# A change to a kernel

A Trainium2 kernel in raw Bass. Each change is traced through the code before it is run; then its result is given, and at the end why.

## The inputs

From the reference program:

~~~python
D_MODEL = 1024
BATCH = 1
SEQ = 512
DEPTH = 2
MEM_LEN = 256
Q_BLOCK = 128
NSA_Q_BLOCK = 32
N_BUCKETS = 32
MAX_DISTANCE = 128
RMS_EPS = 1e-6
ROPE_THETA = 10000.0
NEG_INF = -1e30
D_FF = 2816
A_HEADS = 8
A_KV = 2
A_GRP = A_HEADS // A_KV
A_DH = 64
CMP_LEN = 32
CMP_STRIDE = 16
SLC_LEN = 64
SLC_TOP = 16
WIN = 512
FORCE_BONUS = 1e3
B_HEADS = 8
B_DH = 64
IDX_HEADS = 8
IDX_DH = 32
IDX_TOPK_MAX = 256
C_HEADS = 8
C_Q_RANK = 256
C_KV_RANK = 128
C_DN = 64
C_DR = 32
C_DV = 64
D_HEADS = 4
D_DH = 64
D_DV = 128
X_HEADS = 4
X_DH = 128
N_BIAS_HEADS = A_HEADS + B_HEADS + D_HEADS
EV_SIZES = (A_HEADS * A_DH, 6 * A_KV * A_DH, 3 * A_HEADS,
            B_HEADS * B_DH, B_DH, B_DH, IDX_HEADS * IDX_DH, IDX_DH, IDX_HEADS)
EV_IN = sum(EV_SIZES)
EV_OUT = A_HEADS * A_DH + B_HEADS * B_DH
OD_SIZES = (C_Q_RANK, C_KV_RANK, C_DR, D_HEADS * 2 * D_DH, D_HEADS * 2 * D_DH, D_HEADS * D_DV)
OD_IN = sum(OD_SIZES)
OD_OUT = C_HEADS * C_DV + D_HEADS * D_DV
~~~

The reference program's inputs, by name, type and shape:

~~~text
x: float32 [1, 512, 1024]
mem: float32 [1, 256, 1024]
rel_bias_table: float32 [32, 20]
norm_pre: float32 [2, 4, 1024]
norm_post: float32 [2, 4, 1024]
mem_norm: float32 [2, 1024]
ffn_wg: float32 [2, 2, 1024, 2816]
ffn_wu: float32 [2, 2, 1024, 2816]
ffn_wd: float32 [2, 2, 2816, 1024]
ev_w_in: float32 [1, 1024, 2240]
ev_cmp_pe: float32 [1, 2, 32, 64]
ev_cmp_w: float32 [1, 2, 32, 64, 64]
ev_w_out: float32 [1, 1024, 1024]
od_w_in: float32 [1, 1024, 1952]
od_q_norm: float32 [1, 256]
od_kv_norm: float32 [1, 128]
od_w_uq: float32 [1, 256, 768]
od_w_ukv: float32 [1, 128, 1024]
od_lambda: float32 [1, 4, 64]
od_subln: float32 [1, 128]
od_w_out: float32 [1, 1024, 1024]
xa_wq: float32 [2, 1024, 512]
xa_wkv: float32 [2, 1024, 1024]
xa_wo: float32 [2, 512, 1024]
~~~

## The kernel

This version passes the check below. Parts that the changes do not touch are left out, as marked.

~~~python
import math
import numpy as np
import concourse.bass as bass
from concourse import mybir
F32, F32R, BF16, I32 = mybir.dt.float32, mybir.dt.float32r, mybir.dt.bfloat16, mybir.dt.int32
ACT, ALU = mybir.ActivationFunctionType, mybir.AluOpType
P = 128
D, T, MEM, DFF, DEPTH = 1024, 512, 256, 2816, 2
KC = D // P
NT = T // P
MT = MEM // P
FC = DFF // P
# ... lines 13 to 16 left out
CMP_LEN, CMP_STRIDE = 32, 16
N_CMP = (T - CMP_LEN) // CMP_STRIDE + 1
GC = 32
DN, DR, DV = 64, 32, 128
EPS = 1e-6
NEG = -1e30
TAKEN = -3e38
LAM_INIT = 0.8 - 0.6 * math.exp(-0.3)
LINE = T + P - 1
LINE_BYTES = 128
RSQRT_SEED = float(0x5F340000)
NEWTON_A, NEWTON_B, HALLEY = 1.5254416, -0.5250442, 0.375
# ... lines 29 to 34 stand in the diff
IDX_RING = 4
K_ORDER = (0, 2, 1, 3)
SCALE_AT, TURN_AT, OUT_AT = 3, 4, 6
DOWN_TILES = (8, 7, 7)
EV_IN, OD_IN = 19, 16
IQ, IK, VG, KB, QB, KCMP, VCMP, KS, VS, KW, VW, QA = 0, 2, 3, 4, 5, 9, 10, 11, 12, 13, 14, 15
CQ, CKV, KR, DQ, DK, DVT = 0, 2, 3, 4, 8, 12
C_ID, C_CAUSAL, C_ROPE, C_END = 0, P, P + T, P + 3 * T
G_PRE, G_POST, G_MEM, G_Q, G_KV, G_SUB = 0, 64, 128, 144, 146, 147
G_END = 148
def plan():
    units, chunks, u, c = {}, {}, 0, 0
    def add(name, nu, nc_):
# ... lines 48 to 50 left out
    def ffn(n):
        add(f"up{n}", 2 * FC, 2 * FC)
        add(f"down{n}", 3 * KC, KC)
    def cross(n):
        add(f"xkv{n}", 2 * X_HEADS, 2 * X_HEADS)
        add(f"xq{n}", X_HEADS, X_HEADS)
        add(f"xo{n}", KC // 2, KC)
    ffn(0)
    add("ev_in", EV_IN, EV_IN)
    add("ev_out", KC, KC)
# ... lines 61 to 63 left out
    add("od_in", OD_IN, OD_IN)
    add("uq", 2, C_HEADS)
    add("ukv", 1, 4)
    add("od_out", KC, KC)
# ... lines 68 to 80 left out
def build(nc, a):
# ... lines 82 to 102 left out
    h_hi = keep.put("h_hi", [P, KC, T], F32R)
    h_lo = keep.put("h_lo", [P, KC, T], F32R)
    y_ffn = Region(at_h).put("y_ffn", [P, KC, T], F32)
    r_sb = keep.put("r_tok", [P, T], F32)
    sq = [keep.put(f"sq{j}", [P, T], F32) for j in range(2)]
    sq_sum = keep.put("sq_sum", [P, T], F32)
    step = [keep.put(f"step{j}", [P, T], F32) for j in range(2)]
    gains = keep.put("gains", [P, G_END], F32)
    ident = keep.put("ident", [P, P], F32)
    ident_bf = keep.put("ident_bf", [P, P], BF16)
    columns = keep.put("columns", [P, 3], F32)
    ones, zero = columns[:, 0:1], columns[:, 1:2]
    row_ok = columns[:, 2:3]
# ... lines 116 to 119 left out
    coef = keep.put("coef", [P, 8, 2], F32)
# ... lines 121 to 201 left out
    bank = [nc.alloc_psum_tensor(f"bank{b}", [P, 512], F32) for b in range(8)]
    B_STAT, B_RT = 4, 5
# ... lines 204 to 224 left out
    def post_buf(s, c):
        return (step[0], step[1], sq[0], sq[1])[c - 4] if len(HALVED[s]) > 1 else sq[1]
    B_S = [(0, 1, 2) if n == 3 else (0, 1, 2, 5) for n in range(5)]
    sems = {}
    def sem(name):
        sems.setdefault(name, nc.alloc_semaphore(name))
        return sems[name]
# ... lines 232 to 234 left out
    split_done = sem("split_done")
    unit_done = sem("unit_done")
# ... lines 237 to 241 left out
    sq_done = sem("sq_done")
    sq_added = sem("sq_added")
    pre_added = sem("pre_added")
# ... lines 245 to 248 left out
    x_done = sem("x_done")
# ... lines 250 to 253 left out
    hi_done = sem("hi_done")
    lo_done = sem("lo_done")
# ... lines 256 to 281 left out
    q_nope = sem("q_nope")
    mla_chunk = sem("mla_chunk")
    pool_rope = sem("pool_rope")
    rope_added = sem("rope_added")
    mla_ready = sem("mla_ready")
    diff_out = sem("diff_out")
    sub_sq = sem("sub_sq")
    sub_turned = sem("sub_turned")
    sub_normed = sem("sub_normed")
# ... lines 291 to 296 stand in the diff
    aux_in = sem("aux_in")
    out_done = sem("out_done")
    ones_set = sem("ones_set")
    AUX = {"ev": 48, "mem0": 64, "od": 96, "mem1": 112}
    SQ = {}
    n_sq = n_stat = n_rs = n_rt = n_cp = 0
    for kind, k in [("pre", 0), ("post", 1), ("pre", 1), ("mem", 0), ("post", 2), ("pre", 2), ("post", 3), ("pre", 3),
                    ("post", 4), ("pre", 4), ("post", 5), ("pre", 5), ("cq", 0), ("ckv", 0), ("sub", 0), ("mem", 1),
                    ("post", 6), ("pre", 6), ("post", 7), ("pre", 7), ("post", 8)]:
        SQ[kind, k] = dict(sq=n_sq, stat=n_stat, rs=n_rs, rt=n_rt, cp=n_cp)
# ... lines 307 to 320 left out
    X0 = {s: sum((2 * KC if k in HALVED else KC) for k in range(1, s)) for s in range(9)}
# ... lines 322 to 340 left out
    def kind_of(job):
# ... lines 342 to 345 left out
        s = dict(blocks=i + 1, rows=P, w=w, mask=None, k_lo=None, scale=-DH ** -0.5)
        s.update(opens=True, closes=True, turns=True)
# ... lines 348 to 373 left out
        elif kind == "mla":
            s.update(q=mla_q[0:DN + DR, h, q], k=mla_k[0:DN + DR, h, 0:w], scale=-(DN + DR) ** -0.5,
                     v=[mla_v[:, j, P * (h // 2):P * (h // 2) + P] for j in range(i + 1)],
                     parts=[(0, w, od_causal[:, off:off + w], None)], strip=None, out=(h, slice(0, P), q))
        else:
            s.update(q=xq[:, h, q], k=xkv[:, h, :], scale=-P ** -0.5, w=MEM, blocks=MT,
                     v=[xv[:, h, j, :] for j in range(MT)], parts=[(0, MEM, zero[:, 0:1].to_broadcast([P, MEM]), None)],
# ... lines 381 to 409 left out
    def up_ready(engine, unit, k):
        if k < 3:
            engine.wait_ge(mla_chunk, 3 * unit + k + 1)
        else:
            engine.wait_ge(unit_done, UNIT["uq"] + unit + 1)
    def k_rows(n):
        e = DH * (n % 2)
        return ev[e:e + DH, (KS, KW)[n // 2], :]
    def q_head(g):
        chunk, e = q_chunk(g), DH * (g % 2)
        other = DH - e
        return ev[e:e + DH, chunk, :], q_st[g % 4][e:e + DH, :], q_st[g % 4][other:other + DH, :]
# ... lines 422 to 430 stand in the diff
                sp.dma_start(x[:, c, :], a["x"][:, c, :]).then_inc(x_in[c], 16)
            def stream(u0, n, source, first=0, cols=KC * P):
                for k in range(first, n):
                    if (n - k) % R == 0:
                        break
                    if u0 + k >= R:
                        sp.wait_ge(split_done, u0 + k - R + 1)
                    load((u0 + k) % R, source(k), cols)
# ... lines 439 to 441 left out
                with sp.Fori(0, loops) as i:
                    for b in range(R):
                        sp.wait_ge(split_done, R * i + u0 + k + b - R + 1)
                        load((u0 + k + b) % R, source(R * i + k + b), cols)
            def ffn(f):
                first = 0
                if f == 0:
                    for k in range(R):
# ... lines 450 to 455 stand in the diff
                with sp.Fori(0, KC // R) as i:
                    for b in range(3 * R):
                        n, part = b // 3, b % 3
                        at, t = P * sum(DOWN_TILES[:part]), P * DOWN_TILES[part]
                        sp.wait_ge(split_done, 3 * R * i + u0 + b - R + 1)
                        load((u0 + b) % R, a["w_down"][f, R * i + n][:, at:at + t], t)
            ffn(0)
            stream(UNIT["ev_in"], EV_IN, lambda k: a["w_ev_in"][k])
# ... lines 464 to 476 left out
            for half, t in enumerate(HALF):
                for c in range(0, KC, 2):
                    sp.wait_ge(x_done, X0[8] + KC * half + c + 2)
                    sp.dma_start(a["out"][:, c:c + 2, t], x[:, c:c + 2, t]).then_inc(out_done, 16)
            sp.wait_ge(out_done, 16 * KC)
            sp.wait_ge(lines_out, 32)
        @block.gpsimd
        def _(pool):
            pool.memset(ones[:], 1.0).then_inc(ones_set, 1)
            pool.memset(zero[:], 0.0).then_inc(ones_set, 1)
            pool.memset(table[:], NEG).then_inc(ones_set, 1)
            def split(j, cols, u, loaded, free):
                pool.wait_ge(raw_loaded[j], loaded)
                if free is not None:
                    pool.wait_ge(unit_done, free)
                pool.sem_inc(slot_taken, 1)
                pool.tensor_scalar(w_hi[j][:, 0:cols], raw[j][:, 0:cols], 1.0, 0.0, ALU.mult, ALU.add).then_inc(hi_split, 1)
                pool.wait_ge(hi_split, u + 1)
                pool.tensor_tensor(w_lo[j][:, 0:cols], raw[j][:, 0:cols], w_hi[j][:, 0:cols].bitcast(F32),
                                   ALU.subtract).then_inc(split_done, 1)
# ... lines 497 to 509 left out
            def pre_norm(s):
                for c in range(1, KC):
                    pool.wait_ge(sq_done, SQ["pre", s]["sq"] + c + 1)
                    if c > 1:
                        pool.wait_ge(pre_added, PRE_ADD[s] + c - 1)
                    pool.tensor_tensor(sq_sum[:], sq_sum[:], pre_square(s, c), ALU.add).then_inc(pre_added, 1)
            def pre_norm_halves(s):
                n = PRE_ADD[s]
                for half, last in enumerate((KC - 1, POOL_LAST)):
                    total = sq_sum[:, HALF[half]]
                    for c in range(1, last + 1):
                        pool.wait_ge(sq_done, SQ["pre", s]["sq"] + KC * half + c + 1)
                        if c > 1:
                            pool.wait_ge(pre_added, n)
                        pool.tensor_tensor(total, total, sq_slot(KC * half + c), ALU.add).then_inc(pre_added, 1)
# ... lines 525 to 540 left out
            def q_parts(k0, k1):
# ... lines 542 to 544 left out
                for k in range(k0, k1):
# ... lines 546 to 552 left out
                    pool.tensor_scalar(hi, src, 1.0, 0.0, ALU.mult, ALU.add).then_inc(q_hi_done, 1)
                    pool.wait_ge(q_hi_done, k + 1)
                    pool.tensor_tensor(lo, src, hi.bitcast(F32), ALU.subtract).then_inc(q_lo_done, 1)
                    pool.wait_ge(q_lo_done, k + 1)
            def cmp_tokens(n):
# ... lines 558 to 566 left out
                pool.tensor_tensor(cmp_x[DH * odd:DH * odd + DH, kv, :, g, :], blocks, pe_, ALU.add).then_inc(cmp_x_done, 1)
                pool.wait_ge(cmp_x_done, n + 1)
            def k_low():
                for k, n in enumerate(K_ORDER):
                    pool.wait_ge(k_hi_done, 2 * n + 2)
                    e = slice(DH * (n % 2), DH * (n % 2) + DH)
                    for half in range(2):
                        pool.tensor_tensor(k_st[n][1][DH * half:DH * half + DH, :], k_rows(n),
                                           k_st[n][0][e, :].bitcast(F32), ALU.subtract).then_inc(k_lo_pool, 1)
                        pool.wait_ge(k_lo_pool, 2 * k + half + 1)
            def kb_low():
                pool.wait_ge(k_hi_done, 9)
                pool.tensor_tensor(k_st[4][1][:], ev[:, KB, :], k_st[4][0][:].bitcast(F32), ALU.subtract).then_inc(k_lo_pool, 1)
                pool.wait_ge(k_lo_pool, 9)
            def even_projection():
# ... lines 582 to 584 left out
                for k in range(R, EV_IN):
                    straight(UNIT["ev_in"] + k)
                    if k >= EV_IN - 4:
                        pool.wait_ge(split_done, UNIT["ev_in"] + k + 1)
# ... lines 589 to 597 left out
            for n in range(2):
                if n == 1:
# ... lines 600 to 604 left out
                    pool.wait_ge(split_done, UNIT["ukv"] + 1)
                    pool.wait_ge(chunk_out, CHUNK["uq"] + 2)
                    for k in range(4):
                        rows = slice(DR * k, DR * k + DR)
                        pool.tensor_tensor(mla_q[DN:DN + DR, k, :], rope_x[0][rows, :], rope_x[1][rows, :],
                                           ALU.add).then_inc(pool_rope, 1)
# ... lines 611 to 617 left out
        def _(pe):
            def product(b, j, tile, hi, lo, first, last, n=T, at=0):
                w, out = slice(P * tile, P * tile + P), bank[b][:, at:at + n]
                pe.matmul(out, w_hi[j][:, w], hi, start=first, stop=False)
                pe.matmul(out, w_hi[j][:, w], lo, start=False, stop=False)
                return pe.matmul(out, w_lo[j][:, w], hi, start=False, stop=last)
            def chunk_of_unit(u, c, j, b, hi, lo, n=T):
                pe.wait_ge(split_done, u + 1)
# ... lines 626 to 628 left out
                mm.then_inc(unit_done, 1)
# ... lines 630 to 651 left out
            def half_sums(s, half):
                key, first = ("post", s), HALVED[s][0]
                pe.wait_ge(sq_added, ADD[key] + first - 1)
                pe.wait_ge(sq_done, SQ[key]["sq"] + first + (half + 1) * len(HALVED[s]) - half)
# ... lines 656 to 671 left out
            def post_norm(s, fill=None):
# ... lines 673 to 676 left out
                sums(sq_sum, NT, True, False)
                pe.wait_ge(sq_done, SQ[key]["sq"] + KC)
                sums(sq[1], NT, False, True).then_inc(stat_done, 1)
# ... lines 680 to 682 left out
            def spare_unit(name):
                u, c0 = UNIT[name] + R, CHUNK[name]
                pe.wait_ge(split_done, u + 1)
                pe.wait_ge(chunk_out, c0)
                for c in range(KC):
                    mm = product(bank_of(name, R), u % R, c, h_hi[:, c, :], h_lo[:, c, :], c == 0, c == KC - 1)
                mm.then_inc(unit_done, 1)
            def pre_norm(s, name):
                key, u0, c0 = ("pre", s), UNIT[name], CHUNK[name]
                for t in range(2 * KC + LAG[-1]):
                    for k in range(R):
                        i = t - LAG[k]
                        if not 0 <= i < 2 * KC:
                            continue
                        half, c = divmod(i, KC)
                        if k == 0:
                            pe.wait_ge(hi_done, SPLIT[f"pre{s}"] + i + 1)
                            pe.wait_ge(lo_done, SPLIT[f"pre{s}"] + i + 1)
                        if i == 0:
                            pe.wait_ge(split_done, u0 + k + 1)
                            pe.wait_ge(chunk_out, c0 if len(HALVED[s]) == 1 and k >= 2 else c0 - R + k + 1)
                        mm = product((c0 + k) % R, (u0 + k) % R, c, h_hi[:, c, HALF[half]], h_lo[:, c, HALF[half]],
                                     c == 0, c == KC - 1, T // 2, T // 2 * half)
                        if i == 2 * KC - 1:
                            mm.then_inc(unit_done, 1)
                    if t == 1:
                        half_sums(s, 1)
                    if t == 6:
                        turn_half(s, 1)
                    if t == 2 * KC:
                        pe.wait_ge(pre_added, PRE_ADD[s + 1])
                        sums(sq_sum, NT, True, False)
                        pe.wait_ge(sq_done, SQ[key]["sq"] + 2 * KC)
                        for c in range(POOL_LAST + 1, KC):
                            for j in range(2):
                                mm = pe.matmul(bank[B_STAT][:, 2 + j:3 + j], sq_slot(KC + c)[:, P * j:P * j + P], ones[:],
                                               start=False, stop=c == KC - 1, skip_group_check=True)
                        mm.then_inc(stat_done, 1)
                turn_r(key, NT)
                spare_unit(name)
            def pre_norm_by_halves(s, name):
                key, u0, c0 = ("pre", s), UNIT[name], CHUNK[name]
                for half in range(2):
                    for k in range(R):
                        if half == 0:
                            pe.wait_ge(split_done, u0 + k + 1)
                            pe.wait_ge(chunk_out, c0 + k - R + 1)
                        for c in range(4 * half, 4 * half + 4):
                            pe.wait_ge(lo_done, SPLIT[f"pre{s}"] + c + 1)
                            mm = product((c0 + k) % R, (u0 + k) % R, c, h_hi[:, c, :], h_lo[:, c, :], c == 0, c == KC - 1)
                        if half:
                            mm.then_inc(unit_done, 1)
                            if k == 1:
                                pe.wait_ge(pre_added, PRE_ADD[s + 1])
                                sums(sq_sum, NT, True, True).then_inc(stat_done, 1)
# ... lines 738 to 758 stand in the diff
            def ffn(s, f):
                if s:
                    pre_norm(s, f"up{f}")
                else:
                    first_pre_norm()
                chunks(f"up{f}", 2 * FC, R + 1, h_hi, h_lo)
                name = f"down{f}"
                u0, c0 = UNIT[name], CHUNK[name]
                for n in range(KC - 1):
                    for part, tiles in enumerate(DOWN_TILES):
                        u, k0 = u0 + 3 * n + part, sum(DOWN_TILES[:part])
                        pe.wait_ge(split_done, u + 1)
# ... lines 771 to 774 left out
                        for k in range(k0, k0 + tiles):
                            mm = product(bank_of(name, n), u % R, k - k0, act_hi[:, k, :], act_lo[:, k, :],
                                         k == 0, k == FC - 1)
                        mm.then_inc(unit_done, 1)
                for half, t in enumerate(HALF):
                    pe.wait_ge(chunk_out, c0 + (KC - 1 if half else KC - R))
                    for part, tiles in enumerate(DOWN_TILES):
                        u, k0 = u0 + 3 * (KC - 1) + part, sum(DOWN_TILES[:part])
                        pe.wait_ge(split_done, u + 1)
                        for k in range(k0, k0 + tiles):
                            mm = product(bank_of(name, KC - 1, half), u % R, k - k0, act_hi[:, k, t], act_lo[:, k, t], k == 0, k == FC - 1,
# ... lines 786 to 788 left out
                            if half == 1 and k == k0 + tiles - 1:
                                mm.then_inc(unit_done, 1)
# ... lines 791 to 797 left out
            def turn_rows(key, k, src, tiles):
                n = TURN[key] + k
                for i in range(tiles):
                    mm = pe.transpose(bank[B_T[n % 2]][:, P * i:P * i + P], src[:, P * i:P * i + P], ident[:])
                mm.then_inc(turned, 1)
            def attention(phase, hooks={}):
# ... lines 804 to 806 left out
                def logit(s):
# ... lines 808 to 813 left out
                    if phase == 2 and s == 3:
                        pe.wait_ge(lo_done, SPLIT["ckv"] + 1)
# ... lines 816 to 843 left out
                def output(s):
# ... lines 845 to 850 left out
                    if chunk >= 2 and info["opens"] and tokens.start == 0 and features.start == 0:
                        if phase == 2:
                            pe.wait_ge(sub_sq, chunk - 1)
                        else:
                            pe.wait_ge(lo_done, SPLIT[OUT_KEY[phase]] + chunk - 1)
# ... lines 856 to 870 left out
            def out_projection(name, s, mem):
# ... lines 872 to 880 left out
                def fill(share):
                    if share == 0:
                        pe.wait_ge(lo_done, SPLIT[f"mem{mem}"] + KC)
# ... lines 884 to 888 left out
            def even_mixer(s):
                pre_norm(s, "ev_in")
                c0 = CHUNK["ev_in"]
                def half_chunk(c, part):
                    u, b = UNIT["ev_in"] + c, c0 + c
                    if part == 0:
                        pe.wait_ge(split_done, u + 1)
# ... lines 896 to 898 left out
                    if part:
                        mm.then_inc(unit_done, 1)
# ... lines 901 to 938 left out
                pe.wait_ge(lo_done, SPLIT["ev_o"] + KC)
                out_projection("ev_out", s, 0)
            def cross(s, n):
# ... lines 942 to 951 left out
                pe.wait_ge(lo_done, SPLIT[f"xo{n}"] + X_HEADS)
                for c in range(R):
                    pe.wait_ge(split_done, u0 + c // 2 + 1)
# ... lines 955 to 958 left out
                    if c % 2:
                        mm.then_inc(unit_done, 1)
                for half, t in enumerate(HALF):
                    for c in range(R, KC):
                        pe.wait_ge(split_done, u0 + c // 2 + 1)
# ... lines 964 to 969 left out
                        mm.then_inc(half_done if half == 0 or c % 2 == 0 else unit_done, 1)
# ... lines 971 to 974 left out
            def odd_mixer(s):
# ... lines 976 to 978 left out
                pe.wait_ge(sq_done, SQ["cq", 0]["sq"] + 2)
                sums(sq[0], NT, True, False)
                sums(sq[1], NT, False, True).then_inc(stat_done, 1)
                chunks("od_in", 12, 8, h_hi, h_lo)
                turn_r(("cq", 0), NT)
                pe.wait_ge(sq_done, SQ["ckv", 0]["sq"] + 1)
                sums(sq[0], NT, True, True).then_inc(stat_done, 1)
# ... lines 986 to 996 left out
                for h in range(D_HEADS):
                    for i in range(NT):
                        n = NT * h + i
                        mm = pe.matmul(bank[B_STAT][:, n:n + 1], diff_sq[:, h, P * i:P * i + P], ones[:],
# ... lines 1001 to 1004 left out
                pe.wait_ge(lo_done, SPLIT["ckv"] + 1)
                def up_queries(unit):
                    pe.wait_ge(split_done, uq + unit + 1)
                    for m_ in range(4):
                        for k in range(2):
                            mm = product((c0 + m_) % R, (uq + unit) % R, 2 * m_ + k, cq_hi[:, k, :], cq_lo[:, k, :],
                                         k == 0, k == 1)
                        mm.then_inc(*((mla_chunk, 1) if m_ < 3 else (unit_done, 1)))
                up_queries(0)
                pe.wait_ge(split_done, ukv + 1)
# ... lines 1015 to 1025 left out
                for m_ in range(4):
                    mm = product((c0 + m_) % R, jv, m_, ckv_hi[:], ckv_lo[:], True, True)
                    mm.then_inc(*((mla_chunk, 1) if m_ < 3 else (unit_done, 1)))
# ... lines 1029 to 1033 left out
                def turn_sub(h):
                    if h:
                        pe.wait_ge(sub_normed, h)
                    for i in range(NT):
                        r = rs[:, 3, NT * h + i:NT * h + i + 1].to_broadcast([P, P])
                        mm = pe.transpose(bank[B_RT][:, P * i:P * i + P], r, ident[:])
                    mm.then_inc(sub_turned, 1)
                attention(3, {SUB_AT * (h + 1): lambda h=h: turn_sub(h) for h in range(D_HEADS)})
                pe.wait_ge(lo_done, SPLIT["od_o"] + C_HEADS)
# ... lines 1043 to 1055 left out
            cross(6, 1)
            ffn(7, 3)
        @block.scalar
        def _(act):
            def pre_norm_parts(s):
                def square(c):
                    ring = len(pre_ring(s))
                    if c > ring:
# ... lines 1064 to 1076 stand in the diff
                    if i == 5:
                        act.wait_ge(stat_done, SQ["post", s]["stat"] + 2)
                    if half and c >= 2:
                        act.wait_ge(pre_added, PRE_ADD[s] + c - 1)
                    act.activation(sq_slot(i), x[:, c, HALF[half]], ACT.Square).then_inc(sq_done, 1)
                for i in range(2 * KC):
                    half, c = divmod(i, KC)
                    t, g = HALF[half], G_PRE + KC * s + c
                    if i == (3 if len(HALVED[s]) == 1 else 1):
                        last_half(s, name, y, KC - 1)
                    act.wait_ge(x_done, X0[s] + i + 1)
                    act.activation(hi_copy, x[:, c, t], ACT.Copy, scale=gains[:, g:g + 1]).then_inc(hi_copied, 1)
                    act.activation(h_hi[:, c, t], x[:, c, t], ACT.Copy, scale=gains[:, g:g + 1]).then_inc(hi_done, 1)
                    square(i)
                pre_norm_r(s)
            def first_half(s, name, y, c):
                src = bank[bank_of(name, c)][:, HALF[0]]
                act.wait_ge(half_done, HALF0[s] + c - HALVED[s][0] + 1)
                act.activation(post_buf(s, c)[:, HALF[0]], src, ACT.Square).then_inc(sq_done, 1)
                act.activation(y[:, c, HALF[0]], src, ACT.Copy).then_inc(half_copied, 1)
            def last_half(s, name, y, c):
                src = bank[bank_of(name, c, 1)][:, HALF[1]]
                if c % 2:
                    act.wait_ge(unit_done, UNIT[name] + (3 * KC if len(HALVED[s]) == 1 else c // 2 + 1))
                else:
                    act.wait_ge(half_done, HALF0[s] + 4 + (c - 4) // 2 + 1)
                act.activation(post_buf(s, c)[:, HALF[1]], src, ACT.Square).then_inc(last_sq if c == KC - 1 else sq_done, 1)
                act.activation(y[:, c, HALF[1]], src, ACT.Copy).then_inc(chunk_out, 1)
            def pre_norm_r(s):
                act.wait_ge(r_turned, SQ["pre", s]["rt"] + 1)
                act.activation(r_sb[:], bank[B_RT][:], ACT.Copy).then_inc(r_copied, 1)
            def pre_norm(s):
                pre_norm_parts(s)
                pre_norm_r(s)
            def squares(s, name, y, n0=0, n1=KC):
                key = ("post", s)
                last_unit = UNIT[name] + LAST_UNITS[name.rstrip("0123")]
                for c in range(n0, n1):
                    src = y[:, c, :]
                    if c == KC - 1:
                        act.wait_ge(unit_done, last_unit)
# ... lines 1118 to 1122 left out
                    act.activation((sq_sum if c == 0 else sq[c % 2])[:], src, ACT.Square).then_inc(sq_done, 1)
# ... lines 1124 to 1143 left out
            def copy_rows(key, k, dst, tiles):
# ... lines 1145 to 1147 left out
                act.activation(dst, src, ACT.Copy).then_inc(rows_done, 1)
# ... lines 1149 to 1160 left out
            def attention(phase, hooks={}):
# ... lines 1162 to 1180 left out
                def copy(s):
# ... lines 1182 to 1189 left out
                    act.activation(probTs[t % N_PROBT][0:info["rows"], 0:w], bank[B_T[t % 2]][0:info["rows"], 0:w],
                                   ACT.Copy).then_inc(probT_copied, 1)
                def output_leaves(s):
# ... lines 1193 to 1195 left out
                    if phase == 2:
                        act.activation(diff_o[:, f, :], src[:], ACT.Copy).then_inc(diff_out, 1)
                        act.activation(diff_sq[:, f, :], src[:], ACT.Square).then_inc(sub_sq, 1)
                    else:
                        rows, chunk = out_rows(phase, f)
                        act.activation(h_hi[rows, chunk, :], src[rows, :], ACT.Copy).then_inc(hi_done, 1)
# ... lines 1202 to 1210 left out
            def memory(n, split_key):
                act.wait_ge(lo_done, SPLIT[split_key] + KC)
                act.dma_start(mem_sb[:], a["mem"]).then_inc(aux_in, 16)
                act.wait_ge(aux_in, AUX[f"mem{n}"])
                for c in range(KC):
                    g = G_MEM + KC * n + c
                    act.activation(mem_hi[:, c, :], mem_sb[:, c, :], ACT.Copy, scale=gains[:, g:g + 1]).then_inc(hi_done, 1)
                    if c >= 3:
                        act.wait_ge(sq_added, ADD["mem", n] + c - 2)
                    act.activation((mem_sum if c == 0 else mem_sq[c % 2])[:], mem_sb[:, c, :],
                                   ACT.Square).then_inc(sq_done, 1)
            def memory_r(n):
                act.wait_ge(r_turned, SQ["mem", n]["rt"] + 1)
                act.activation(r_mem[:], bank[B_RT][:, 0:MEM], ACT.Copy).then_inc(r_copied, 1)
            def even_mixer(s):
# ... lines 1226 to 1228 left out
                act.dma_start(ev_causal[:], a["consts"][:, C_CAUSAL:C_CAUSAL + T]).then_inc(aux_in, 16)
# ... lines 1230 to 1234 left out
                act.activation(gates[:], ev_v[:, 2, :, DH:DH + 3 * A_HEADS], ACT.Exp, scale=-1.0).then_inc(gate_exp, 1)
# ... lines 1236 to 1243 left out
                def k_high(n):
                    for half in range(2):
                        act.activation(k_st[n][0][DH * half:DH * half + DH, :], k_rows(n), ACT.Copy).then_inc(k_hi_done, 1)
# ... lines 1247 to 1254 left out
                act.activation(k_st[4][0][:], ev[:, KB, :], ACT.Copy).then_inc(k_hi_done, 1)
# ... lines 1256 to 1261 left out
                for g in range(2):
                    act.activation(kc[DH * g:DH * g + DH, GC * g:GC * g + N_CMP], bank[4][0:DH, N_CMP * g:N_CMP * g + N_CMP],
                                   ACT.Copy).then_inc(rows_done, 1)
                act.wait_ge(cmp_done, 2)
                act.activation(vcT[:], bank[5][0:DH, 0:2 * N_CMP], ACT.Copy).then_inc(rows_done, 1)
                act.wait_ge(cmp_done, 3)
                for g in range(2):
                    cols = slice(DH * g, DH * g + DH)
                    act.activation(vc[GC * g:GC * g + N_CMP, cols], bank[4][0:N_CMP, P + DH * g:P + DH * g + DH],
                                   ACT.Copy).then_inc(rows_done, 1)
# ... lines 1272 to 1276 left out
            def cross(s, n):
                pre_norm(s)
# ... lines 1279 to 1282 left out
            def odd_mixer(s):
# ... lines 1284 to 1286 left out
                for k in range(2):
                    act.wait_ge(chunk_out, c0 + CQ + k + 1)
                    act.activation(sq[k][:], od[:, CQ + k, :], ACT.Square).then_inc(sq_done, 1)
                act.wait_ge(stat_done, SQ["cq", 0]["stat"] + 1)
                act.activation(sq[0][:], od[:, CKV, :], ACT.Square).then_inc(sq_done, 1)
                for k in range(2):
                    act.wait_ge(mla_ready, k + 1)
                    act.activation(cq_hi[:, k, :], od[:, CQ + k, :], ACT.Copy).then_inc(hi_done, 1)
# ... lines 1295 to 1297 left out
                act.activation(ckv_hi[:], od[:, CKV, :], ACT.Copy).then_inc(hi_done, 1)
                attention(2)
                act.wait_ge(logit_done, JOB0[3])
                act.dma_start(rope_t[:], a["consts"][:, C_ROPE:C_END].rearrange("p (k t) -> p k t", k=2)).then_inc(aux_in, 16)
                act.dma_start(od_causal[:], a["consts"][:, C_CAUSAL:C_CAUSAL + T]).then_inc(aux_in, 16)
                b0 = CHUNK["uq"]
                for k in range(4):
                    up_ready(act, 1, k)
                    src = bank[(b0 + k) % R]
                    act.activation(mla_q[0:DN, 2 * k, :], src[0:DN, :], ACT.Copy).then_inc(q_nope, 1)
                    act.activation(mla_q[0:DN, 2 * k + 1, :], src[DN:P, :], ACT.Copy).then_inc(chunk_out, 1)
                act.wait_ge(krope_done, 1)
                for i in range(NT):
                    act.activation(mla_v[:, i, :], bank[4 + i][:], ACT.Copy).then_inc(q_nope, 1)
                for k in range(4):
                    up_ready(act, 2, k)
                    act.activation(mla_k[0:DN, 2 * k, :], bank[(b0 + k) % R][0:DN, :], ACT.Copy).then_inc(q_nope, 1)
                def sub_high(h):
                    act.wait_ge(sub_normed, h + 1)
                    act.activation(h_hi[:, 4 + h, :], diff_o[:, h, :], ACT.Copy).then_inc(sub_hi, 1)
                attention(3, hooks={SUB_AT * (h + 1) + 2: lambda h=h: sub_high(h) for h in range(D_HEADS)})
                act.wait_ge(sub_lo, D_HEADS)
                memory(1, "od_o")
                squares(s + 1, "od_out", od_y, 0, 5)
# ... lines 1322 to 1332 stand in the diff
            act.wait_ge(rows_done, 2)
            act.dma_start(lines_dram, lines[:]).then_inc(lines_out, 16)
# ... lines 1335 to 1340 stand in the diff
            act.dma_start(line_rows, rows).then_inc(lines_out, 16)
            ffn(0, 0)
            even_mixer(1)
            cross(2, 0)
            ffn(3, 1, ("xo0", x_y))
            ffn(4, 2, ("down1", y_ffn))
            odd_mixer(5)
            cross(6, 1)
            ffn(7, 3, ("xo1", x_y))
        @block.vector
        def _(dve):
# ... lines 1352 to 1357 left out
            def rsqrt_op(k, d, at=0, w=NT):
                y0, y1, t_sb, y = (rs[:, j, at:at + w] for j in range(4))
                stat = bank[B_STAT][:, at:at + w]
                value, part, t = (bank[B_STAT][:, 64 + 16 * j + at:64 + 16 * j + at + w] for j in range(3))
                if k not in (0, 7):
                    dve.wait_ge(dve_done, rs_at[0])
                if k == 0:
                    ins = dve.tensor_scalar(value, stat, 1.0 / d, EPS, ALU.mult, ALU.add)
                elif k == 1:
                    ins = dve.tensor_scalar(y0.bitcast(I32), value.bitcast(I32), -0.5, RSQRT_SEED, ALU.mult, ALU.add)
                elif k == 2:
                    ins = dve.scalar_tensor_tensor(part, value, HALLEY * NEWTON_B, y0, ALU.mult, ALU.mult)
                elif k == 3:
                    ins = dve.tensor_tensor(t, part, y0, ALU.mult)
                elif k == 4:
                    ins = dve.scalar_tensor_tensor(y1, t, HALLEY * NEWTON_A, y0, ALU.add, ALU.mult)
                elif k == 5:
                    ins = dve.scalar_tensor_tensor(part, value, HALLEY ** -2, y1, ALU.mult, ALU.mult)
                elif k == 6:
                    ins = dve.tensor_tensor(t, part, y1, ALU.mult)
                elif k == 7:
                    ins = dve.tensor_tensor(t_sb, part, y1, ALU.mult)
                elif k == 8:
                    ins = dve.scalar_tensor_tensor(part, t, -10.0 / 3.0, t_sb, ALU.add, ALU.mult)
                else:
                    dve.scalar_tensor_tensor(y, part, 5.0, y1, ALU.add, ALU.mult).then_inc(rsqrt_done, 1)
# ... lines 1384 to 1391 left out
            def pre_norm(s, c):
                g = G_PRE + KC * s + c
                dve.wait_ge(hi_done, SPLIT[f"pre{s}"] + c + 1)
                dve.scalar_tensor_tensor(h_lo[:, c, :], x[:, c, :], gains[:, g:g + 1], h_hi[:, c, :].bitcast(F32),
                                         ALU.mult, ALU.subtract).then_inc(lo_done, 1)
# ... lines 1397 to 1399 left out
            def seam(s, y, mem=None):
                rsqrt(("post", s), NT, D)
                dve.wait_ge(r_turned, SQ["post", s]["rt"] + 1)
                def scaled(c):
                    g = G_POST + KC * (s - 1) + c
                    if c >= 2:
                        dve.wait_ge(x_done, X0[s] + c - 1)
                    dve.scalar_tensor_tensor(bank[B_STEP[c % 2]][:], y[:, c, :], gains[:, g:g + 1], bank[B_RT][:],
                                             ALU.mult, ALU.mult).then_inc(dve_done, 1)
                    n_small[0] += 1
                scaled(0)
                for c in range(KC):
                    dve.wait_ge(dve_done, n_small[0])
                    dve.tensor_tensor(x[:, c, :], x[:, c, :], bank[B_STEP[c % 2]][:], ALU.add).then_inc(x_done, 1)
# ... lines 1414 to 1422 left out
            def seam_halves(s, name, y):
# ... lines 1424 to 1434 left out
                def scaled(i):
# ... lines 1436 to 1443 left out
                    dve.scalar_tensor_tensor(scaled_y[i % 2], y[:, c, t], gains[:, g:g + 1], r_half[half],
                                             ALU.mult, ALU.mult).then_inc(dve_done, 1)
                    n_small[0] += 1
                def add(i):
# ... lines 1448 to 1450 left out
                    dve.tensor_tensor(x[:, c, t], x[:, c, t], scaled_y[i % 2], ALU.add).then_inc(x_done, 1)
                def low(i):
# ... lines 1453 to 1455 left out
                    dve.scalar_tensor_tensor(h_lo[:, c, t], x[:, c, t], gains[:, g:g + 1], hi_copy.bitcast(F32),
                                             ALU.mult, ALU.subtract).then_inc(lo_done, 1)
# ... lines 1458 to 1469 left out
            def leave(name, c, unit, dst, r):
                dve.wait_ge(unit_done, UNIT[name] + unit)
                b = bank_of(name, c)
                dve.tensor_tensor(dst, bank[b][:, 0:r.shape[-1]], r, ALU.mult).then_inc(chunk_out, 1)
            def add_square(s, c):
                key = ("post", s)
                dve.wait_ge(sq_done, SQ[key]["sq"] + c + 1)
                if c > 1:
                    dve.wait_ge(sq_added, ADD[key] + c - 1)
                dve.tensor_tensor(sq_sum[:], sq_sum[:], sq[c % 2][:], ALU.add).then_inc(sq_added, 1)
            def halved_chunks(s, name, y, unit_of):
                first = HALVED[s][0]
                for c in range(first):
                    if c >= 2:
                        add_square(s, c - 1)
                    dve.wait_ge(unit_done, UNIT[name] + unit_of(c))
                    dve.tensor_copy(y[:, c, :], bank[bank_of(name, c)][:]).then_inc(chunk_out, 1)
                add_square(s, first - 1)
            def output_chunks(s, name, y, unit_of, c0=0, c1=KC):
                key = ("post", s)
                for c in range(c0, c1):
                    if c >= 2:
                        add_square(s, c - 1)
                    dve.wait_ge(unit_done, UNIT[name] + unit_of(c))
                    if c == KC - 1:
                        dve.wait_ge(sq_done, SQ[key]["sq"] + KC)
# ... lines 1496 to 1532 left out
            def attention(phase, hooks={}):
# ... lines 1534 to 1557 left out
                def scale(s):
                    j, info, prob = j0 + s, infos[s], probs_of(phase, s)
                    dve.wait_ge(coef_done, j + 1)
                    if phase == 2 and info["turns"]:
# ... lines 1562 to 1564 left out
                        dve.scalar_tensor_tensor(prob[:, 0:w], prob[:, 0:w], coef[:, j % 8, 0:1],
                                                 probs_of(phase, s - 1)[:, 0:w], ALU.mult, ALU.add).then_inc(scaled, 1)
# ... lines 1567 to 1574 left out
                def low(s):
                    f = infos[s]["out"][0]
                    rows, chunk = out_rows(phase, f)
                    dve.wait_ge(hi_done, SPLIT[OUT_KEY[phase]] + f + 1)
                    dve.tensor_tensor(h_lo[rows, chunk, :], bank[B_O[f % 2]][rows, :], h_hi[rows, chunk, :].bitcast(F32),
                                      ALU.subtract).then_inc(lo_done, 1)
# ... lines 1581 to 1590 left out
            def even_mixer(s):
# ... lines 1592 to 1609 left out
                for k in range((NT - 1) * IDX_HEADS):
# ... lines 1611 to 1619 left out
                    dve.scalar_tensor_tensor(sc, relu[k % IDX_RING][:, 0:w], ev_v[:, 2, i, 88 + h:89 + h],
                                             sc if h else ev_causal[:, off:off + w], ALU.mult,
                                             ALU.add).then_inc(idx_added, 1)
# ... lines 1623 to 1638 left out
                for i, (_, sc) in enumerate(tiles_):
                    dve.wait_ge(dve_done, n_small[0] - NT + 2 + i)
                    dve.tensor_scalar(taken_mask[:, i, 0:P * (i + 2)], sc, TAKEN / 2, NEG, ALU.is_gt,
                                      ALU.mult).then_inc(mask_done, 1)
# ... lines 1643 to 1658 left out
            def odd_mixer(s):
# ... lines 1660 to 1664 left out
                for key, d, cs, g0, lo in ((("cq", 0), 2 * P, (CQ, CQ + 1), G_Q, (cq_lo[:, 0, :], cq_lo[:, 1, :])),
# ... lines 1666 to 1669 left out
                    for k, c in enumerate(cs):
                        dve.scalar_tensor_tensor(od[:, c, :], od[:, c, :], gains[:, g0 + k:g0 + k + 1], bank[B_RT][:],
                                                 ALU.mult, ALU.mult).then_inc(mla_ready, 1)
                    for k, c in enumerate(cs):
                        hi = cq_hi[:, k, :] if key[0] == "cq" else ckv_hi[:]
                        dve.wait_ge(hi_done, SPLIT[key[0]] + k + 1)
                        dve.tensor_tensor(lo[k], od[:, c, :], hi.bitcast(F32), ALU.subtract).then_inc(lo_done, 1)
# ... lines 1677 to 1680 left out
                small(dve.tensor_tensor(step[1][e, :], od[0:DR, KR, :], rope_t[0:DR, 0, :], ALU.mult))
                small(dve.tensor_tensor(step[0][e, :], od[DR:2 * DR, KR, :], rope_t[DR:2 * DR, 1, :], ALU.mult))
                dve.tensor_tensor(step[1][e, :], step[1][e, :], step[0][e, :], ALU.add).then_inc(krope_done, 1)
                for k in range(4):
                    up_ready(dve, 0, k)
                    dve.tensor_tensor(rope_x[k][:], bank[(CHUNK["uq"] + k) % R][:], rope_t[:, k % 2, :],
                                      ALU.mult).then_inc(chunk_out, 1)
                dve.wait_ge(chunk_out, CHUNK["uq"] + 4)
                for k in range(4):
                    rows = slice(DR * k, DR * k + DR)
                    dve.tensor_tensor(mla_q[e, 4 + k, :], rope_x[2][rows, :], rope_x[3][rows, :], ALU.add).then_inc(rope_added, 1)
# ... lines 1692 to 1696 left out
                def norm_sub(h):
                    dve.wait_ge(sub_turned, h + 1)
                    dve.wait_ge(diff_out, h + 1)
                    dve.scalar_tensor_tensor(diff_o[:, h, :], diff_o[:, h, :], lam[:, 5:6], bank[B_RT][:],
                                             ALU.mult, ALU.mult).then_inc(sub_normed, 1)
                def sub_low(h):
                    dve.wait_ge(sub_hi, h + 1)
                    dve.tensor_tensor(h_lo[:, 4 + h, :], diff_o[:, h, :], h_hi[:, 4 + h, :].bitcast(F32),
                                      ALU.subtract).then_inc(sub_lo, 1)
# ... lines 1706 to 1709 left out
                output_chunks(s + 1, "od_out", od_y, lambda c: c + 1, 0, R)
                rsqrt(("mem", 1), MT, D)
                output_chunks(s + 1, "od_out", od_y, lambda c: c + 1, R, KC)
                dve.wait_ge(r_copied, SQ["mem", 1]["cp"] + 1)
                seam(s + 1, od_y, 1)
            dve.wait_ge(start_in, 16 * 3)
            for k in range(2):
                dve.tensor_tensor_reduce(out=lam_pr[:, k, :], in0=lam_in[:, 2 * k, :], in1=lam_in[:, 2 * k + 1, :],
# ... lines 1718 to 1733 stand in the diff
            for at_, to in ((0, 1), (3, 5), (7, 8)):
                half = gains[:, G_POST + KC * at_:G_POST + KC * to]
                small(dve.tensor_scalar(half, half, 0.5, None, ALU.mult))
            dve.wait_ge(lines_out, 16)
            ffn(0, 0)
            even_mixer(1)
            cross(2, 0)
            ffn(3, 1)
# ... lines 1742 to 1745 left out
def constants():
    c = np.zeros((P, C_END), np.float32)
    c[:, C_ID:C_ID + P] = np.eye(P)
# ... lines 1749 to 1756 left out
    row_ok = (np.arange(P) >= CMP_LEN - 1).astype(np.float32).reshape(P, 1)
# ... lines 1758 to 1764 left out
    return c, onehot, row_ok
# ... lines 1766 to 1769 left out
def kernel(x, mem, rel_bias_table, norm_pre, norm_post, mem_norm, ffn_wg, ffn_wu, ffn_wd,
# ... lines 1771 to 1774 left out
    consts, onehot, row_ok = constants()
    ins = {"consts": consts, "onehot": onehot, "row_ok": row_ok}
# ... lines 1777 to 1780 left out
    ins["gains"] = np.concatenate([vectors(norm_pre), vectors(norm_post), vectors(mem_norm), vectors(od_q_norm),
# ... lines 1782 to 1824 left out
~~~

## The check

Each version is built for the chip and then run in the instruction-level simulator with its race detector on. The run must end, and the outputs must be finite and agree with the reference within bounds. A version can fail by a data race, a semaphore race, a deadlock, NaN or inf, wrong values, a read of memory that it has not written, or a refusal by the build. The simulator fills memory that was never written with NaN and refuses most reads of bytes that still belong to an earlier tile. The race detector takes semaphore waits and drains, with what follows from them, as order. Queue order serves between TensorE's matmuls and transposes, except in the row-tile case below; on another engine it does not order a compute instruction's write after an earlier compute instruction's read, whatever the distance. It also counts as data races, when nothing orders them, two engines on one PSUM bank and 32-partition quadrant, reads included; two matmuls from different row tiles of one tiling mode into one bank and quadrant; and two Pool instructions in which different Q7 cores both read or both write the same 16 partitions, the cores being counted from each operand's start partition. A wait on an engine's compute instruction covers its earlier compute instructions. Most reads of SBUF or PSUM bytes last written under another tensor's name are refused, padding included.

## Change 1, to the kernel above

~~~diff
--- before.py
+++ after.py
@@ -29,6 +29,8 @@
 R = 4
 HALF = (slice(0, T // 2), slice(T // 2, T))
 LAG = (0, 0, 2, 5)
+FIRST_LAG = (0, 3, 5, 7)
+FIRST_SUMS, FIRST_TURN = 9, 11
 HALVED = {1: (7,), 3: (4, 5, 6, 7), 4: (7,), 5: (7,), 7: (4, 5, 6, 7), 8: (7,)}
 POOL_LAST = 5
 N_LOGIT, N_PROB, N_PROBT = 3, 5, 3
@@ -291,6 +293,8 @@
     sub_hi = sem("sub_hi")
     sub_lo = sem("sub_lo")
     const_in = sem("const_in")
+    gains_in = sem("gains_in")
+    first_hi = sem("first_hi")
     x_in = [sem(f"x_in{c}") for c in range(KC)]
     start_in = sem("start_in")
     lines_out = sem("lines_out")
@@ -422,9 +426,6 @@
     with nc.Block() as block:
         @block.sync
         def _(sp):
-            sp.dma_start(ident[:], a["consts"][:, C_ID:C_ID + P]).then_inc(const_in, 16)
-            sp.dma_start(gains[:], a["gains"]).then_inc(const_in, 16)
-            sp.dma_start(row_ok[:], a["row_ok"]).then_inc(const_in, 16)
             def load(j, src, cols):
                 sp.dma_start(raw[j][:, 0:cols], src).then_inc(raw_loaded[j], 16)
             def load_x(c):
@@ -450,6 +451,8 @@
                         load(k, a["w_up"][0, k], KC * P)
                         for c in range(4 * k, 4 * k + 4) if k < 2 else ():
                             load_x(c)
+                    sp.dma_start(ident[:], a["consts"][:, C_ID:C_ID + P]).then_inc(const_in, 16)
+                    sp.dma_start(row_ok[:], a["row_ok"]).then_inc(const_in, 16)
                     first = R
                 stream(UNIT[f"up{f}"], 2 * FC, lambda k: a["w_up"][f, k], first)
                 u0 = UNIT[f"down{f}"]
@@ -738,21 +741,23 @@
                             if k == 2:
                                 turn_r(key, NT)
             def first_pre_norm():
-                pe.wait_ge(split_done, 1)
-                for c in range(KC):
-                    pe.wait_ge(lo_done, c + 1)
-                    mm = product(0, 0, c, h_hi[:, c, :], h_lo[:, c, :], c == 0, c == KC - 1)
-                mm.then_inc(unit_done, 1)
-                for k in range(1, R):
-                    if k == 2:
+                for t in range(KC + FIRST_LAG[-1]):
+                    for k in range(R):
+                        c = t - FIRST_LAG[k]
+                        if not 0 <= c < KC:
+                            continue
+                        if k == 0:
+                            pe.wait_ge(lo_done, c + 1)
+                        if c == 0:
+                            pe.wait_ge(split_done, k + 1)
+                        mm = product(k, k, c, h_hi[:, c, :], h_lo[:, c, :], c == 0, c == KC - 1)
+                        if c == KC - 1:
+                            mm.then_inc(unit_done, 1)
+                    if t == FIRST_SUMS:
                         pe.wait_ge(pre_added, 7)
                         sums(sq_sum, NT, True, True).then_inc(stat_done, 1)
-                    pe.wait_ge(split_done, k + 1)
-                    for c in range(KC):
-                        mm = product(k, k, c, h_hi[:, c, :], h_lo[:, c, :], c == 0, c == KC - 1)
-                    mm.then_inc(unit_done, 1)
-                    if k == 2:
-                        pe.wait_ge(const_in, 48)
+                    if t == FIRST_TURN:
+                        pe.wait_ge(const_in, 32)
                         turn_r(("pre", 0), NT)
                 pe.wait_ge(rows_done, 2)
                 spare_unit("up0")
@@ -1064,13 +1069,25 @@
                         act.wait_ge(pre_added, PRE_ADD[s] + c - ring)
                     act.activation(pre_square(s, c), x[:, c, :], ACT.Square).then_inc(sq_done, 1)
                 for c in range(KC):
-                    if s:
-                        act.wait_ge(x_done, X0[s] + c + 1)
-                    else:
-                        act.wait_ge(x_in[c], 16)
+                    act.wait_ge(x_done, X0[s] + c + 1)
                     g = G_PRE + KC * s + c
                     act.activation(h_hi[:, c, :], x[:, c, :], ACT.Copy, scale=gains[:, g:g + 1]).then_inc(hi_done, 1)
                     square(c)
+            def first_norm_parts():
+                for c in range(KC):
+                    copy = bank[(B_STAT, B_RT)[c % 2]]
+                    act.wait_ge(x_in[c], 16)
+                    if c >= 2:
+                        act.wait_ge(lo_done, c - 1)
+                    g = G_PRE + c
+                    act.activation(copy[:].bitcast(F32R), x[:, c, :], ACT.Copy, scale=gains[:, g:g + 1]).then_inc(first_hi, 1)
+                    act.activation(h_hi[:, c, :], x[:, c, :], ACT.Copy, scale=gains[:, g:g + 1]).then_inc(hi_done, 1)
+                for c in range(KC):
+                    if c in (1, 2):
+                        act.wait_ge(lo_done, KC if c == 1 else KC - 1)
+                    if c >= 3:
+                        act.wait_ge(pre_added, c - 2)
+                    act.activation((bank[(B_STAT, B_RT)[c % 2]] if c else sq_sum)[:], x[:, c, :], ACT.Square).then_inc(sq_done, 1)
             def pre_norm_halves(s, name, y):
                 def square(i):
                     half, c = divmod(i, KC)
@@ -1322,11 +1339,13 @@
                 memory_r(1)
                 squares(s + 1, "od_out", od_y, 5, KC)
             act.wait_ge(ones_set, 3)
+            act.dma_start(gains[:], a["gains"]).then_inc(gains_in, 16)
             act.dma_start(onehot[:], a["onehot"]).then_inc(start_in, 16)
             act.dma_start(table[0:BUCKETS, :], a["table"]).then_inc(start_in, 16)
             act.dma_start(lam_in[:], a["lam"].partition_broadcast(P)).then_inc(start_in, 16)
-            act.wait_ge(const_in, 48)
-            pre_norm_parts(0)
+            act.activation(coef[:, 0, 0:1], zero, ACT.Copy)
+            act.wait_ge(gains_in, 16)
+            first_norm_parts()
             act.wait_ge(turned, 1)
             act.activation(lines[:, 0:512], bank[6][0:BIAS_HEADS, :], ACT.Copy).then_inc(rows_done, 1)
             act.activation(lines[:, 512:LINE + 1], bank[7][0:BIAS_HEADS, 0:LINE + 1 - 512], ACT.Copy).then_inc(rows_done, 1)
@@ -1335,6 +1354,7 @@
             pre_norm_r(0)
             act.wait_ge(dve_done, 2)
             act.activation(lam[:, 3:5], lam[:, 1:3], ACT.Exp).then_inc(lam_exp, 1)
+            act.wait_ge(const_in, 32)
             act.activation(ident_bf[:], ident[:], ACT.Copy).then_inc(lam_exp, 1)
             act.wait_ge(lines_out, 16)
             rows = bass.AP(lines_dram.tensor, 0, [[LINE + 1, BIAS_HEADS], [0, P], [1, LINE + 1]])
@@ -1718,16 +1738,19 @@
                                          scale=1.0, scalar=0.0, op0=ALU.mult, op1=ALU.add,
                                          accum_out=lam[:, 1 + k:2 + k]).then_inc(dve_done, 1)
                 n_small[0] += 1
-            dve.wait_ge(const_in, 48)
+            dve.wait_ge(gains_in, 16)
             for c in range(KC):
-                dve.wait_ge(x_in[c], 16)
-                pre_norm(0, c)
-                if c:
-                    dve.wait_ge(sq_done, c + 1)
-                    if c > 1:
-                        dve.wait_ge(pre_added, c - 1)
-                    dve.tensor_tensor(sq_sum[:], sq_sum[:], sq[c % 2][:], ALU.add).then_inc(pre_added, 1)
+                copy = bank[(B_STAT, B_RT)[c % 2]]
+                dve.wait_ge(first_hi, c + 1)
+                dve.scalar_tensor_tensor(h_lo[:, c, :], x[:, c, :], gains[:, G_PRE + c:G_PRE + c + 1], copy[:],
+                                         ALU.mult, ALU.subtract).then_inc(lo_done, 1)
+            for c in range(1, KC):
+                dve.wait_ge(sq_done, c + 1)
+                if c > 1:
+                    dve.wait_ge(pre_added, c - 1)
+                dve.tensor_tensor(sq_sum[:], sq_sum[:], bank[(B_STAT, B_RT)[c % 2]][:], ALU.add).then_inc(pre_added, 1)
             pre_norm_r(0)
+            dve.wait_ge(const_in, 32)
             dve.wait_ge(lam_exp, 1)
             small(dve.tensor_scalar(lam[:, 0:1], lam[:, 4:5], lam[:, 3:4], LAM_INIT, ALU.subtract, ALU.subtract))
             small(dve.tensor_scalar(lam[:, 5:6], gains[:, G_SUB:G_SUB + 1], 1.0 - LAM_INIT, None, ALU.mult))
~~~

### Trace

1. Hunks in order.
   - Constants: `FIRST_LAG = (0, 3, 5, 7)`, `FIRST_SUMS, FIRST_TURN = 9, 11`.
   - Semaphores: `gains_in` and `first_hi` are new.
   - Sync queue head: the `ident`, `gains` and `row_ok` loads are removed.
   - Sync `ffn(0)`: `ident` and `row_ok` are loaded after the first R weight units and x, on `const_in` (total 32).
   - PE `first_pre_norm`: a lagged wavefront over banks 0-3, sums at t=9 into `B_STAT`, turn at t=11 into `B_RT`, `const_in` wait 32.
   - ACT: `pre_norm_parts` loses its s=0 branch. `first_norm_parts` writes banks 4/5, `h_hi`, `sq_sum`, and increments `first_hi`, `hi_done`, `sq_done`.
   - ACT start: `gains` DMA on `gains_in`, a Copy into `coef[:, 0, 0:1]`, a wait on `gains_in`.
   - ACT later: `const_in` 32 before `ident_bf`.
   - DVE start: waits `gains_in` and `first_hi`, writes `h_lo` from the PSUM copy, adds squares from banks 4/5, waits `const_in` 32.

2. Loads. `ident` plus `row_ok` give 2 x 16 = 32, matching the printed waits of 32 on PE, ACT and DVE. The Trainium skill's DMA page says only the full count means that all data landed; 32 is the full count of both. The first R weight loads are issued before any `split_done` wait in the printed lines, so `ident` is not held behind a consumer. Whether an unseen line waits on `const_in` is not visible and no verdict rests on it.

3. `gains`. The DMA is issued on ACT after `ones_set` 3. ACT waits `gains_in` 16 before `first_norm_parts`, and DVE waits it before its first `gains[:, G_PRE + c:...]` read. `gains_in` has one increment of 16, so the wait is exact. The later halving of `gains` touches columns from `G_POST` = 64 up, while the early ACT reads touch columns 0 to 7. No overlap.

4. `act.activation(coef[:, 0, 0:1], zero, ACT.Copy)`. `zero` is written by Pool and covered by `act.wait_ge(ones_set, 3)`. The output is an fp32 [P,1] SBUF operand, legal for ACT. Could it collide with a later `coef` writer? A wait on the increment of a later ACT compute instruction, such as `first_hi`, covers it, and DVE waits on `first_hi` long before attention. The operand and its early ordering close.

5. Do the PSUM copies on banks 4/5 collide between ACT and DVE?
   - c=0: ACT writes bank 4, `first_hi` = 1; DVE reads bank 4, `lo_done` = 1.
   - c=1: ACT writes bank 5 while DVE may read bank 4; the banks differ.
   - c=2: ACT waits `lo_done` 1, then writes bank 4, whose reader is finished.
   - c=7: ACT waits `lo_done` 6, which is the read at c=5 of bank 5.
   
   The line `act.wait_ge(lo_done, c - 1)` closes this. Both engines use 4-byte elements, and the DVE instruction has one tensor input in PSUM, so the operand rules for PSUM hold.

6. Squares on the same banks.
   - c=0 writes `sq_sum`; nothing earlier holds it.
   - c=1 waits `lo_done` 8, the last read of bank 5. c=2 waits `lo_done` 7, the last read of bank 4.
   - c=3 waits `pre_added` 1, the add of c=1 from bank 5. c=7 waits `pre_added` 5, the add of c=5.
   
   DVE waits `sq_done` c+1 before each add, and `pre_added` c-1 for its own in-place chain: c=2 waits 1, c=7 waits 6. This closes.

7. DVE's x reads have lost `dve.wait_ge(x_in[c], 16)`. ACT waits `x_in[c]` before the instruction that raises `first_hi` to c+1, and DVE waits that value. The order follows through ACT.

8. PE wavefront, by hand.
   - t=0: k=0, c=0. The waits are `pe.wait_ge(lo_done, 1)` and `pe.wait_ge(split_done, 1)`, then `product(0, 0, 0, h_hi[:, 0, :], h_lo[:, 0, :], True, False)`.
   - t=3: k=0 takes c=3, k=1 takes c=0 with `split_done` 2.
   - t=7: k=0 takes c=7 and increments `unit_done` to 1; k=1 c=4, k=2 c=2, k=3 c=0 with `split_done` 4.
   - t=9: k=1 c=6, k=2 c=4, k=3 c=2, then `pre_added` 7 and the sums.
   - t=10, 12, 14: the last chunks of k=1, 2, 3, so `unit_done` rises in unit order to 4.
   
   Each accumulation group has its own bank, so no start flag clears another group's bits.

9. Sums and turn. `pre_added` 7 follows the last DVE read of banks 4 and 5 and, through `sq_done`, the last ACT write. `sums` in bank 4 is ordered. `turn_r` at t=11 comes later and overwrites bank 5, which is free by the same chain. Can these waits cycle? `pre_added` 7 needs ACT and DVE work fed by x and `gains`, never a PE product. No cycle appears.

10. Who orders the write of `h_hi[:, c, :]` before the PE read? ACT writes it in its own instruction, after the copy:
    `act.activation(copy[:].bitcast(F32R), ...).then_inc(first_hi, 1)`
    `act.activation(h_hi[:, c, :], ...).then_inc(hi_done, 1)`
    DVE waits `dve.wait_ge(first_hi, c + 1)` and reads `copy`, not `h_hi`. It then increments `lo_done`. So `lo_done` = c+1 implies `first_hi` = c+1 and everything on ACT up to the copy of chunk c. The `h_hi` write of chunk c comes behind that copy and is not included.

11. Does another PE wait supply it? For k=0 the waits are `lo_done` c+1 and, at c=0 only, `split_done` 1. `split_done` comes from Pool after `raw_loaded`; for the first R units Pool's split waits on nothing that follows `hi_done`. No `hi_done` wait stands in the new `first_pre_norm`.
    - c=0: `lo_done` 1 covers copy 0 only. The write of `h_hi[:, 0, :]` is unordered with the matmul that reads it.
    - c=4: `lo_done` 5 covers copy 4 and ACT's earlier `h_hi` writes 0 to 3, not 4.
    - c=7: `lo_done` 8 covers copy 7 and not `h_hi[:, 7, :]`.
    
    The k=1 products at c=0 to 4 come after k=0 has waited for c+4, so those chunks are covered; k=0 itself is exposed.

12. Test against the previous code: there DVE waited `hi_done` inside `pre_norm(0, c)`, reading `h_hi`, so `lo_done` c+1 carried the `h_hi` write with it. The halved `pre_norm`, which also subtracts from a separate `hi_copy`, has PE wait both `hi_done` and `lo_done`. Only the new first norm combines a separate copy with a lone `lo_done` wait.

13. What shows first? ACT writes `h_hi` about while DVE computes the low part, and the first product also needs a weight load and a Pool split, so the bytes may well be written in time at c=0. The missing order remains on every schedule, since waits alone count across engines.

14. Weighing. Banks 4/5, the squares, `gains`, `ident` and the wavefront counts hold in the printed lines. The one fault is an SBUF read by TensorE of `h_hi[:, c, :]` against the ACT write, with no semaphore path between them, first at c=0. A failure as a read of memory that it has not written would need the read to come early in time and is less likely. The forecast is a data race on `h_hi`.

Verdict before the run: it fails with a data race (chance of passing: 4 in 100).

### Result

The version failed with a data race.

~~~text
RaceCondition: Single-core race (core 0)
READ(h_hi_62) without proper synchronization with prior op WRITE(h_hi_62) which is Activation instruction #7, but this READ is only synchronized with Activation instructions through #6.
Prior Instruction I-12404 : ACT Activation out=[dt.float32r@h_hi_62_set:[[4096, 128], [1, 512]]] in=[dt.float32@x_res_49_set:[[4096, 128], [1, 512]], 0, dt.float32@gains_71_set:[[148, 128], [1, 1]], 0] func=ActivationFunctionType.Copy  update:S[hi_done]++1
Current Instruction I-2989 :  PE Matmult wait:S[split_done]>=1 out=[dt.float32@bank0_set:[[512, 128], [1, 512]]] in=[dt.float32r@h_hi_62_set:[[4096, 128], [1, 512]], dt.float32r@w_hi0_54_set:[[1024, 128], [1, 128]]] start_tensor_calc=True stop_tensor_calc=False tile_size=(128, 128) tile_position=(0, 0) 
~~~

## Trying a fix

Steps 10 and 11 found it: PE matmul I-2989 reads `h_hi` behind `split_done` 1 and `lo_done` 1, covering Activation instructions through #6; the write raising `hi_done` is #7. A `hi_done` wait at `k == 0` supplies the order without delaying DVE, and later k follow.

~~~diff
--- before.py
+++ after.py
@@ -748,4 +748,5 @@
                             continue
                         if k == 0:
+                            pe.wait_ge(hi_done, c + 1)
                             pe.wait_ge(lo_done, c + 1)
                         if c == 0:
~~~

ACT raises `hi_done` once per chunk in `first_norm_parts`, before any other printed increment of it, so c + 1 covers exactly the `h_hi` write of chunk c. ACT needs x, `gains` and older `lo_done` counts for it, and nothing from PE, so no cycle with PE arises. The new risk is a fault that the first race hid, such as an unprinted early reader of `ident`, `row_ok` or `coef`; the printed counts otherwise hold, which favours a pass. Chance of passing: 87 in 100.

The patched version passed the check.

The pass confirms that the `hi_done` wait closes the reported race and that no hidden fault fails the check; the patched version was not run on a chip. The patch cures the fault, and it keeps the PSUM copies and the wavefront. It gives up only the chance that PE starts a chunk before its `h_hi` write ends. Swapping the two ACT writes, so that `first_hi` follows `h_hi`, would be another place, but no run tested it.

## Why change 1 failed

The deciding rule is the check's: only semaphore waits, drains and what follows from them order two engines. Before the change, DVE's `pre_norm(0, c)` waited `hi_done`, so `lo_done` carried the `h_hi` write to PE. The Trainium skill's architecture page calls unsynchronised access to the same memory a real hazard, so a chip is exposed too, though whether stale bytes would be read there was not run.

The trace in hindsight. The trace's forecast of the race was right, and steps 10 and 11 decided it. Recounted, the wavefront numbers hold: last chunks at t=7, 10, 12 and 14. Step 11 leans on partly left-out Pool code, and the message's "only synchronized with Activation instructions through #6" settles that doubt for the first product. Step 4 rests on unseen `coef` writers, and step 9 on the left-out body of `turn_r`; the patched version's pass shows that neither fails this check. Step 13's remark that the bytes may be written in time is a guess about timing that was not run on a chip.

To carry over. When a change makes a helper engine read a separate copy instead of the buffer that a third engine consumes, check that the consumer is still ordered after the write of that buffer, by a wait of its own or through another one, because the helper's semaphore may no longer carry it.
